# A change to a kernel

A Trainium2 kernel in raw Bass. Each change is traced through the code before it is run; then its result is given, and at the end why.

## The inputs

From the reference program:

~~~python
D_MODEL = 2048
BATCH = 1
SEQ = 256
DEPTH = 1
CHUNK = 64
EPS = 1e-6
S5_GROUPS = 32
S5_GROUP_DIM = 16
S5_WIDTH = S5_GROUPS * S5_GROUP_DIM
S5_STATE = 64
S5_DT_MIN = 1e-3
S5_DT_MAX = 1e-1
HG_HEADS = 6
HG_DK = 128
HG_DV = 128
HG_KEY_WIDTH = HG_HEADS * HG_DK
HG_WIDTH = HG_HEADS * HG_DV
ML_HEADS = 4
ML_DH = 192
ML_WIDTH = ML_HEADS * ML_DH
ML_CONV = 4
MIX_WIDTH = S5_WIDTH + HG_WIDTH + ML_WIDTH
N_BRANCH = 3
FFN_DIM = 5632
FFN_CONV = 3
IN_WIDTHS = (S5_WIDTH,
             HG_KEY_WIDTH, HG_KEY_WIDTH,
             HG_WIDTH, HG_WIDTH,
             ML_WIDTH, ML_WIDTH, ML_WIDTH,
             ML_HEADS, ML_HEADS,
             N_BRANCH * D_MODEL)
IN_TOTAL = 12040
_first_inputs = first_inputs
_narrow_inputs = first_inputs
MLA_HEADS = 8
Q_LORA = 512
KV_LORA = 512
QK_NOPE = 128
QK_ROPE = 64
V_DIM = 128
ROPE_THETA = 10000.0
Q_BLOCK = 128
DIL_HEADS = 8
DIL_DIM = 128
DIL_PATTERNS = ((128, 1), (512, 4), (2048, 16))
DIL_BLOCK = 64
N_BRANCH_2 = 2
def setup_inputs(seed=0):
    out = dict(first_inputs(seed))
    for name, value in second_inputs(seed + 1).items():
        if name != "x":
            out[name + "_2"] = value
    return out
def setup_inputs(seed=0):
    import zlib
    import numpy as np
    out = dict(_drawn_inputs(seed))
    spreads = {}
    factors = {'g_mix_2': 8.0,
     'b_gate_2': 8.0,
     'g_cq_2': 8.0,
     'w_uq_2': 8.0,
     'g_ckv_2': 8.0,
     'w_ukv_2': 6.286,
     'g_q_nope_2': 8.0,
     'g_q_rope_2': 8.0,
     'g_k_nope_2': 8.0,
     'g_k_rope_2': 8.0,
     'g_q_dil_2': 64.0,
     'g_k_dil_2': 64.0,
     'w_o_mla_2': 6.285,
     'g_ffn_2': 29.765}
    for name, (base, spread) in spreads.items():
        noise = np.random.default_rng([zlib.crc32(name.encode()), seed]).standard_normal(out[name].shape)
        drawn = base * np.exp(spread * noise) if base else spread * noise
        out[name] = __import__('jax').numpy.asarray(drawn.astype(out[name].dtype))
    for name, factor in factors.items():
        out[name] = (out[name] * factor).astype(out[name].dtype)
    return out
~~~

## The kernel

This version passes the check below. Parts that the changes do not touch are left out, as marked.

~~~python
from contextlib import ExitStack
import numpy as np
import concourse.bass as bass
from concourse import mybir
F32 = mybir.dt.float32
R32 = mybir.dt.float32r
I32 = mybir.dt.int32
ALU = mybir.AluOpType
ACT = mybir.ActivationFunctionType
AX = mybir.AxisListType
P = 128
T = 256
TB = T // P
D = 2048
KT = D // P
EPS = 1e-6
RING = 4
UNIT = KT * P
AHEAD = 2
S5_TILES = 4
S5_STATES = 16
S5_STEPS = 8
S5_SIDE = 16
S5_ROWS = 32
HG = 6
ML = 4
ML_DH = 192
ML_TILES = 6
FF = 5632
FF_TILES = FF // P
DOWN = FF_TILES // 4
W_SHIFT = 960
LATE = 12
SPLIT_UP = 34
HEADS = 8
SLOPES = [2.0 ** -(h + 1) for h in range(HEADS)]
MASKED = -1e30
TWO_PI = 2 * np.pi
PI_HI, PI_MID = 6.28125, 0.0019350051879882812
PI_LO = TWO_PI - PI_HI - PI_MID
ROUND = 1.5 * 2 ** 23
PI_IN = 3.1415925
VEC = [("mix_norm", 16), ("final_norm", 16), ("ffn_norm", 16), ("g_mix", 16), ("g_ffn", 16),
       ("b_gate", 32), ("ffn_conv", 4 * 88), ("ml_conv", 5 * 6), ("s5_d", 4), ("b_glu", 4), ("hg_lb", 6),
       ("hg_norm", 6), ("ml_norm", 6), ("g_cq", 4), ("g_ckv", 4), ("g_q_nope", 1), ("g_k_nope", 1),
       ("g_q_rope", 2), ("g_k_rope", 2), ("g_q_dil", 1), ("g_k_dil", 1), ("lam_re", 16), ("lam_im", 16),
       ("log_dt", 16), ("b_ig", 1), ("b_fg", 1)]
VAT, _n = {}, 0
for _name, _w in VEC:
    VAT[_name] = _n
    _n += _w
VCOLS = _n
U0, CX0, F0, O0, Q0, OG0 = 0, 4, 10, 16, 22, 28
M_TILES = 34
PIECES = []
for _h in range(ML):
    _j = 3 * (_h // 2)
    PIECES.append([(_j, 0, 128, 0), (_j + 1, 0, 64, 128)] if _h % 2 == 0
                  else [(_j + 1, 64, 128, 0), (_j + 2, 0, 128, 64)])
# ... lines 60 to 66 stand in the diff
    return (2, c - 2 * KT) if c >= 2 * KT else ((1 if c < 20 else 0), c - KT)
def gate_tile(c):
    for first, last, at in ((0, 20, 62), (20, 38, 28), (38, 46, 82), (46, 48, 90)):
        if first <= c < last:
            return at + c - first
GATE_TILE = {gate_of(c): gate_tile(c) for c in range(GATES)}
WHOLE2 = 3
SPLIT2 = IN2 + GATES2 + TOKENS2
class Count:
    def __init__(self, sem):
        self.sem, self.base, self.i, self.per, self.k = sem, 0, None, 0, 0
    def add(self, n=1):
        self.k += n
    def value(self):
        if self.i is None or self.per == 0:
            return self.base + self.k
        return self.i * self.per + (self.base + self.k)
    def enter(self, i, per):
        self.base, self.k, self.i, self.per = self.base + self.k, 0, i, per
    def leave(self, rounds):
        assert self.k == self.per, (self.k, self.per)
        self.base, self.k, self.i, self.per = self.base + self.per * rounds, 0, None, 0
class Units:
    def __init__(self, landed, rounded, lowered, consumed, drained):
        self.pos = 0
        self.landed, self.rounded, self.lowered, self.consumed, self.drained = (
            [Count(s) for s in sems] for sems in (landed, rounded, lowered, consumed, drained))
    def next(self, drained=True, split=False):
        s = self.pos % RING
        self.pos += 1
        self.landed[s].add(16)
        before, free = self.consumed[s].value(), self.drained[s].value()
        self.consumed[s].add()
        if split:
            self.rounded[s].add()
            self.lowered[s].add()
        if drained:
            self.drained[s].add()
        return s, self.landed[s].value(), before, self.consumed[s].value(), free
    def enter(self, i, turns=1, drained=1, split=0):
        self.turns = turns
        for counts, per in ((self.landed, 16), (self.rounded, split), (self.lowered, split),
                            (self.consumed, 1), (self.drained, drained)):
            for c in counts:
                c.enter(i, per * turns)
# ... lines 112 to 116 left out
        for _ in range(n):
# ... lines 118 to 131 left out
def build(nc, t, out):
    with ExitStack() as ctx:
# ... lines 134 to 142 left out
        vec = sb("vec", [P, VCOLS])
        cst = sb("cst", [P, 3, P])
        pick = sb("pick", [P, 3, 2 * HEADS - 1])
        w_if = sb("w_if", [P, KT, 32 + ML])
        ones = sb("ones", [P, P])
        acol = sb("acol", [P, TB, ML])
        lb = sb("lb", [P, 4, HG])
# ... lines 150 to 157 left out
        arena = sb("arena", [P, ARENA])
# ... lines 159 to 169 left out
        in2 = [part[:, k] for part, n in ((in2_early, 8), (in2_mid, 3), (in2_next, 1), (in2_late, KT - LATE))
# ... lines 171 to 175 left out
        u_high = alias("u_high", arena_base, [P, S5_TILES, T], 127)
# ... lines 177 to 183 left out
        ups = [part[:, k] for part in (up_early, up_late) for k in range(8)]
        acts_both = alias("acts_both", arena_base, [P, 2, FF_TILES, T], 0)
        acts_low, acts_high = acts_both[:, 0], acts_both[:, 1]
        MT = tiles(0, M_TILES)
        VN = arena[:, 34 * T:46 * T].rearrange("p (b h c) -> p b h c", b=TB, c=P)
        W = 94 * T
        CONV, CA, QH, KH = tiles(78 * T, 6), MT[:, CX0:CX0 + 6], tiles(W + 6 * T, 6), tiles(W + 12 * T, 6)
        rows = arena[0:ML, W + 18 * T:W + 24 * T].rearrange("p (k t) -> p k t", t=T)
        MB, TH = tiles(W + 24 * T, 4), tiles(W + 28 * T, 4)
        PM = arena[:, W:W + 6 * T].rearrange("p (h c) -> p h c", h=ML)
        HH, MSQ = CA, QH
        HK, HPR, HX1 = tiles(W, 6), tiles(W + 6 * T, 6), tiles(W + 12 * T, 6)
        HX0, HF, HQ = MT[:, CX0:CX0 + 6], MT[:, F0:F0 + 6], MT[:, Q0:Q0 + 6]
        PD = tiles(W + 18 * T, 6)
        PO = arena[:, W + 24 * T:W + 27 * T].rearrange("p (h c) -> p h c", h=HG)
# ... lines 199 to 205 left out
        c_re, c_im, c_new, c_tmp = (arena[:, a * T:(a + 2) * T].rearrange("p (n c) -> p n c", c=S5_ROWS)
# ... lines 207 to 244 left out
        hmask_landed, band_landed, x_stored = sem("hmask_landed"), sem("band_landed"), sem("x_stored")
        ones_set = sem("ones_set")
        dve_chain, act_chain = sem("dve_chain"), sem("act_chain")
        norm_squared, norm_summed = sem("norm_squared"), sem("norm_summed")
        norm_mean, norm_rooted, norm_done = sem("norm_mean"), sem("norm_rooted"), sem("norm_done")
        norm_rows, norm_spread = sem("norm_rows_ready"), sem("norm_rows_spread")
# ... lines 251 to 259 left out
        hg_x, hg_scored, hg_taken, hg_out, hg_kept = (sem("hg_x"), sem("hg_scored"), sem("hg_taken"),
# ... lines 261 to 265 left out
        s5_c_made = sem("s5_output_matrix_made")
        s5_pre, s5_gelu = sem("s5_pre"), sem("s5_gelu")
        s5_gate, s5_done = sem("s5_gate"), sem("s5_done")
        s5_b_landed, s5_c_landed, s5_out = sem("s5_b_landed"), sem("s5_c_landed"), sem("s5_out")
# ... lines 270 to 292 left out
        def v(name, n=0, rows_=P):
            c = VAT[name] + n
            return vec[0:rows_, c:c + 1]
        def all_tiles(sq, n):
            return [[(ones[:], sq[:, k]) for k in range(n)]]
        def picked(h, part=0):
            return pick[:, part, HEADS - 1 - h:2 * HEADS - 1 - h]
# ... lines 300 to 306 left out
        NORMS = [
            X_NORM,
            dict(src=HH, sq=MSQ, rows=ML, n=ML_DH, groups=[
                [(picked(h, 1 + a // 64 if b - a < P else 0), MSQ[:, k]) for k, a, b, _ in PIECES[h]]
                for h in range(ML)]),
            dict(src=HO, sq=HSQ, rows=HG, groups=each_tile(HSQ, HG), n=P),
# ... lines 313 to 332 left out
        def _(sp):
            units = Units(landed, rounded, lowered, consumed, drained)
            gains = VAT["mix_norm"] + KT
# ... lines 336 to 349 left out
            sp.dma_start(vec[:, 0:gains], t["vec"][:, 0:gains]).then_inc(gain_landed, 16)
# ... lines 351 to 355 left out
            sp.dma_start(vec[:, gains:], t["vec"][:, gains:]).then_inc(vec_landed, 16)
# ... lines 357 to 361 left out
            sp.dma_start(hmask, t["hmask"]).then_inc(hmask_landed, 16)
# ... lines 363 to 378 left out
            for part in range(2):
                for half in range(2):
                    c = slice(half * 4 * ML_DH, (half + 1) * 4 * ML_DH)
                    load_half(t["w_qk"][part][:, c], 4 * ML_DH, after=[part, part + 2])
# ... lines 383 to 388 left out
            sp.wait_ge(norm_done, 3)
            sp.dma_start(s5_c, t["s5_c"]).then_inc(s5_c_landed, 16)
# ... lines 391 to 436 left out
        def _(pe):
# ... lines 438 to 563 left out
            casts = [0]
            def spread_rows():
                rows_ = NORMS[norm[0] - 1]["rows"]
                casts[0] += 1
                pe.wait_ge(norm_rows, casts[0])
                for h in range(rows_):
                    last = mm(bank[4 + h // 2][:, h % 2], spread(h, P), xrs[:])
                last.then_inc(norm_spread, 1)
            def rows_back():
                pe.wait_ge(norm_done, norm[0])
            def banks_back():
                pe.wait_ge(norm_mean, norm[0])
            def turn_factor(factor):
                for b in range(TB):
                    c = slice(b * ML, (b + 1) * ML)
                    last = mm(bank[RING + 1][:, 1, c], factor[0:ML, b * P:(b + 1) * P], ident[0:ML, 0:ML])
# ... lines 580 to 620 left out
            pe.wait_ge(norm_done, 1)
# ... lines 622 to 627 left out
            for k in range(KT):
                last = mm(bank[7][0:32 + ML, 0], w_if[:, k], hT[:, k], k == 0, k == KT - 1)
# ... lines 630 to 651 left out
            for part in range(2):
                if part:
                    pe.wait_ge(qk_ready, 1)
                for h in range(ML):
                    if h % 2 == 0:
                        s = take_half()
                    for o, q0, q1, e in PIECES[h]:
                        for n, (k, _, _, _) in enumerate(PIECES[h]):
# ... lines 660 to 668 left out
            for b in range(TB):
                mm(bank[4][:, 0, b * ML:(b + 1) * ML], rows[:, 2, b * P:(b + 1) * P], ident[0:ML, 0:ML])
            for h in range(ML):
                last = mm(bank[5 + h // 2][:, h % 2], spread(h, ML), rows[:, 3])
# ... lines 673 to 676 left out
            for h in range(ML):
                last = mm(bank[5 + h // 2][:, h % 2], spread(h, ML), rows[:, 5])
# ... lines 679 to 681 left out
            for h in range(ML):
                for b in range(TB):
                    for n, (k, p0, p1, _) in enumerate(PIECES[h]):
                        last = mm(bank[4 + h][:, b, b * P:T], KH[p0:p1, k, b * P:(b + 1) * P],
                                  QH[p0:p1, k, b * P:T], n == 0, n == 1)
                last.then_inc(ml_scored, 1)
            gate()
            pe.wait_ge(ml_p, ML)
            for h in range(ML):
# ... lines 691 to 696 left out
            for h in range(ML):
                for k, p0, p1, e in PIECES[h]:
                    c = h * ML_DH + e
                    mm(bank[4 + k // 2][p0:p1, k % 2], vals[:, 0, c:c + p1 - p0], PM[:, h, 0:T], True, False)
                    last = mm(bank[4 + k // 2][p0:p1, k % 2, P:T], vals[:, 1, c:c + p1 - p0],
# ... lines 702 to 709 left out
            for lvl in range(9):
                pe.wait_ge(hg_x, lvl + 1)
                if lvl:
                    pe.wait_ge(hg_taken, lvl)
                X = [HX0, HX1][lvl % 2]
                for h in range(HG):
                    if lvl == 8:
                        last = mm(bank_row[4 + h // 4][:, h % 4 * P:(h % 4 + 1) * P], X[:, h, 0:P], X[:, h, P:T])
                    else:
                        for b in range(TB):
                            c = slice(b * P, (b + 1) * P)
                            last = mm(bank[4 + h // 2][:, h % 2, c], (X if lvl else HK)[:, h, c],
                                      (X if lvl else HQ)[:, h, c])
                last.then_inc(hg_scored, 1)
                if lvl < 8:
                    gate()
            pe.wait_ge(hg_taken, 9)
            for h in range(HG):
                mm(bank[4 + h // 2][:, h % 2, 0:P], VN[:, 0, h], PD[:, h, 0:P])
                mm(bank[4 + h // 2][:, h % 2, P:T], VN[:, 0, h], PO[:, h], True, False)
                last = mm(bank[4 + h // 2][:, h % 2, P:T], VN[:, 1, h], PD[:, h, P:T], False, True)
            last.then_inc(hg_out, 1)
            gate()
            sum_squares()
            gate()
            spread_rows()
            gate()
            rows_back()
            def s5_feed(f):
                if f:
                    pe.wait_ge(s5_in, f)
                for part in range(2):
                    c = (4 * (f // 2) + 2 * part + f % 2) * P
                    for n in range(4):
                        r = slice(S5_ROWS * n, S5_ROWS * (n + 1))
                        last = mm(bank[4 + n][:, part], s5_b[r, c:c + P], MT[r, U0 + f])
                last.then_inc(s5_fed, 1)
            def s5_output(f):
                pe.wait_ge(s5_states, f + 1)
                if f == 0:
                    pe.wait_ge(s5_c_made, 1)
                else:
                    pe.wait_ge(s5_pre, f)
                for n in range(4):
                    o = bank[0][S5_ROWS * n:S5_ROWS * (n + 1)]
                    mm(o[:, 0], c_new[:, 4 * f + n], SR[:, n])
                for n in range(4):
                    o = bank[0][S5_ROWS * n:S5_ROWS * (n + 1)]
                    mm(o[:, 1], c_new[:, 4 * f + n], tmp_r[:, n], True, False)
                    mm(o[:, 1], c_im[:, 4 * f + n], SI[:, n], False, False)
                    last = mm(o[:, 1], c_im[:, 4 * f + n], tmp_i[:, n], False, True)
                last.then_inc(s5_out, 1)
            pe.wait_ge(norm_done, 3)
            pe.wait_ge(s5_b_landed, 16)
# ... lines 764 to 771 stand in the diff
            for c in range(GATES_FED, GATES):
                gate()
            pe.wait_ge(s5_gelu, 1)
            for f in range(S5_TILES):
                if f % 2 == 0:
                    s = take_half()
                for k in range(S5_TILES):
                    c = (f % 2 * S5_TILES + k) * P
                    last = mm(bank[4 + f // 2][:, f % 2], half_raw[:, s, c:c + P], GA[:, k], k == 0, k == 3)
                if f % 2:
                    last.then_inc(half_consumed[s], 1)
            y = [(u_high[:, k], y_low[:, U0 + k]) for k in range(4)]
            for m, at in enumerate((Q0, O0)):
                y += [(y_high[:, 6 * m + k], y_low[:, at + k]) for k in range(6)]
            def branches(first):
                def body(s):
# ... lines 788 to 794 stand in the diff
                return body
            unit_split(branches(True))
            for j in range(3):
                unit_split(branches(False))
            rounds_split(3, branches(False))
            merged_out(out_both)
            raw_unit(lambda waits: project_pairs(ups, waits))
            for j in range(3):
                unit_split(project_pairs(ups))
            rounds_split(21, project_pairs(ups))
            down(0)
            raw_unit(lambda waits: project_pairs(in2, waits), second=True)
            unit_split(project_pairs(in2))
            rounds_split(2, project_pairs(in2))
            banks_back()
            rows_back()
            turn_factor(in2_rs)
            rounds_split(4, project_pairs(in2))
            for g in range(GATES2):
                unit_split(project_pairs(in2))
                if g in (4, 10):
                    banks_back()
                if g in (17, 24):
                    rows_back()
                if g in (0, 4, 10, 17, 24):
                    sum_squares()
                if g in (14, 21):
                    spread_rows()
            tokens(True, in2_high, in2_low)
            tokens(False, in2_high, in2_low)
            def latent(src):
                def body(s, at):
                    for o in range(4):
                        for k in range(4):
                            c = (o * 4 + k) * P
                            last = mm(bank[at + o // 2][:, o % 2], ring[:, s, c:c + P], src[:, k], k == 0, k == 3)
                    return last
                return body
            def latent_tokens(s, at):
                for b in range(TB):
                    for k in range(4):
                        last = mm(bank_row[at + b], CKV[:, k, b * P:(b + 1) * P],
                                  ring[:, s, k * 512:(k + 1) * 512], k == 0, k == 3)
                return last
            latent_slots = []
            def latent_unit(j, body):
# ... lines 841 to 847 left out
            pe.wait_ge(norm_done, N_CKV + 1)
# ... lines 849 to 856 left out
            def scores(i):
# ... lines 858 to 860 left out
                if h == HEADS:
                    pe.wait_ge(norm_done, N_KD + 1)
                if h == 0:
                    pe.wait_ge(norm_done, N_KN + 1)
# ... lines 865 to 906 left out
            for i in range(2 * HEADS):
# ... lines 908 to 920 left out
                if i == 0:
                    pe.wait_ge(norm_done, N_KN + 1)
# ... lines 923 to 944 left out
        def _(act):
# ... lines 946 to 949 left out
            def link(ins):
                ins.then_inc(act_chain, 1)
                chain.add()
                act.wait_ge(act_chain, chain.value())
# ... lines 954 to 980 left out
            def tokens(dst, g, split, factor=None, first=False):
# ... lines 982 to 988 left out
                for b in range(TB):
                    A(dst[:, b, 4 * g:4 * g + 4].rearrange("p h c -> p (h c)"), bank_row[banks[b]],
                      ACT.Copy, scale=1.0 if factor is None else factor[:, b, 0:1]).then_inc(drained[banks[b]], 1)
# ... lines 992 to 1045 left out
            def square():
                n = NORMS[norm[0]]
                norm[0] += 1
                act.wait_ge(norm_done, norm[0] - 1)
# ... lines 1050 to 1077 left out
            for j in range(10):
# ... lines 1079 to 1081 left out
                if j == 1:
                    act.wait_ge(vec_landed, 16)
                    c = VAT["log_dt"]
                    A(s5c[:, 0], vec[:, c:c + S5_STATES], ACT.Exp).then_inc(s5_fn, 1)
                if j == 8:
# ... lines 1087 to 1089 left out
                    A(lb[:, 1], lb[:, 0], ACT.Exp).then_inc(lb_exp, 1)
# ... lines 1091 to 1094 left out
            link(A(acol[:], bank[RING + 1][:, 1, 0:TB * ML].rearrange("p (b h) -> p b h", h=ML), ACT.Copy))
            for g in range(3):
                tokens(VN, g, True, acol)
            def apply(n, function):
                s, _, _, _, free = units.next()
                act.wait_ge(drained[s], free + 1)
                A(MT[:, n], MT[:, n], function).then_inc(mix_done, 1)
# ... lines 1102 to 1152 left out
            A(acol[:], bank[4][:, 0, 0:TB * ML].rearrange("p (b h) -> p b h", h=ML), ACT.Copy)
# ... lines 1154 to 1162 left out
            for h in range(ML):
# ... lines 1164 to 1190 left out
            for c in range(19, GATES_FED):
                round_gate()
                gate(c)
            act.wait_ge(s5_out, S5_TILES)
            act.wait_ge(norm_done, 3)
            for m, at in enumerate((Q0, O0)):
                A(y_high[:, 6 * m:6 * m + 6], MT[:, at:at + 6], ACT.Copy).then_inc(y_rounded, 1)
            round_gate()
            gate(GATES_FED)
            act.wait_ge(s5_pre, S5_TILES)
            A(GA, GA, ACT.Gelu_apprx_tanh).then_inc(s5_gelu, 1)
            for c in range(GATES_FED + 1, GATES - 1):
# ... lines 1203 to 1209 left out
            for f in range(S5_TILES):
                last = A(MT[:, U0 + f], bank[4 + f // 2][:, f % 2], ACT.Sigmoid, bias=v("b_glu", f))
            last.then_inc(s5_gate, 1)
            round_weights(UNIT)
            act.wait_ge(s5_done, 1)
            A(u_high[:], MT[:, U0:U0 + S5_TILES], ACT.Copy).then_inc(y_rounded, 1)
# ... lines 1216 to 1226 left out
            def pair_round(i, cols, late, first=False):
                for j in range(2):
                    round_weights(cols[2 * j])
                    if first and j == 0:
                        root()
                        act.wait_ge(norm_done, norm[0])
# ... lines 1233 to 1276 left out
            for u in range(IN2 + GATES2):
# ... lines 1278 to 1280 left out
                if u == 14:
                    act.wait_ge(factor_turned, 2)
                    link(A(acol[:], bank[RING + 1][:, 1, 0:TB * ML].rearrange("p (b h) -> p b h", h=ML), ACT.Copy))
# ... lines 1284 to 1294 left out
                if g == 8:
                    act.wait_ge(norm_done, N_CKV + 1)
# ... lines 1297 to 1336 left out
            act.wait_ge(norm_done, N_QR + 1)
# ... lines 1338 to 1385 left out
        def _(dve):
# ... lines 1387 to 1390 left out
            M, ADD, SUB, MAX, MIN = ALU.mult, ALU.add, ALU.subtract, ALU.max, ALU.min
            def link(ins):
                ins.then_inc(dve_chain, 1)
                chain.add()
                dve.wait_ge(dve_chain, chain.value())
            def stt(o, a, s, b, op0=M, op1=M, **kw):
                return V.scalar_tensor_tensor(out=o, in0=a, scalar=s, in1=b, op0=op0, op1=op1, **kw)
            def tt(o, a, b, op=M):
                return V.tensor_tensor(o, a, b, op)
            ahead = Units(landed, rounded, lowered, consumed, drained)
            def lower_weights(cols):
                s, _, _, _, _ = ahead.next(False, split=True)
                dve.wait_ge(rounded[s], ahead.rounded[s].value())
                tt(w_low[:, s, 0:cols], ring[:, s, 0:cols], w_high[:, s, 0:cols].bitcast(F32), SUB)\
# ... lines 1405 to 1427 left out
            casts = [0]
            def row_factors():
                n = NORMS[norm[0]]
                norm[0] += 1
                casts[0] += 1
                dve.wait_ge(norm_summed, norm[0])
                ms, rs, tmp = xms[0:n["rows"]], xrs[0:n["rows"]], xtmp[0:n["rows"]]
                V.tensor_scalar(ms, bank[4][0:n["rows"], 0], 1.0 / n["n"], EPS, M, ADD).then_inc(norm_mean, 1)
                dve.wait_ge(norm_rooted, norm[0])
                link(V.reciprocal(rs, rs))
                link(tt(tmp, ms, rs))
                link(tt(tmp, tmp, rs))
                link(V.tensor_scalar(tmp, tmp, -0.5, 1.5, M, ADD))
                tt(rs, rs, tmp).then_inc(norm_rows, 1)
            def factor(h):
                return bank[4 + h // 2][:, h % 2]
# ... lines 1444 to 1451 left out
            for k in range(KT):
                dve.wait_ge(start_rounded, k + 1)
                stt(mix_low[:, k], xT[:, k], v("mix_norm", k), mix_high[:, k].bitcast(F32), M, SUB)\
# ... lines 1455 to 1470 left out
            V.tensor_copy(xtmp[:, 0:1], xrs[:, 0:1]).then_inc(norm_done, 1)
            c = VAT["lam_re"]
            lr, li = vec[:, c:c + S5_STATES], vec[:, c + S5_STATES:c + 2 * S5_STATES]
            dt_, e_, th, kk, r1, kc, r2, mag, sn, cs, den, cr, ci, nci, t1, am1 = (s5c[:, j] for j in range(16))
            zr, zi = s5c[:, 2], s5c[:, 3]
            def reduced(o, k, shift):
                link(V.tensor_scalar(k, th, 1.0 / TWO_PI, shift / TWO_PI, M, ADD))
                link(V.tensor_scalar(k, k, ROUND, None, ADD))
                link(V.tensor_scalar(k, k, ROUND, None, SUB))
                link(stt(o, k, -PI_HI, th, M, ADD))
                link(stt(o, k, -PI_MID, o, M, ADD))
                link(stt(o, k, -PI_LO, o, M, ADD))
                link(V.tensor_scalar(o, o, shift, PI_IN, ADD, MIN))
                return V.tensor_scalar(o, o, -PI_IN, None, MAX)
            def unit_modulus(re, im):
                link(tt(den, re, re))
                link(tt(t1, im, im))
                link(tt(den, den, t1, ADD))
                link(V.tensor_scalar(den, den, -0.5, 1.5, M, ADD))
                link(tt(re, re, den))
                link(tt(im, im, den))
# ... lines 1492 to 1496 left out
            def s5_angles_shifted():
                reduced(r2, kc, float(np.pi / 2)).then_inc(s5_arg, 1)
                c = VAT["hg_lb"]
                tt(lb[:, 0], vec[:, c:c + HG], vec[:, c:c + HG], SUB).then_inc(lb_arg, 1)
            def hg_bounds():
                dve.wait_ge(lb_exp, 1)
                link(V.reciprocal(lb[:, 2], lb[:, 1]))
                link(tt(lb[:, 2], lb[:, 2], lb[:, 1]))
                link(tt(lb[:, 0], lb[:, 2], lb[:, 2], SUB))
                link(V.tensor_scalar(lb[:, 1], lb[:, 0], -1.0, 1.0, M, ADD))
# ... lines 1507 to 1513 left out
            def s5_power(k):
# ... lines 1515 to 1517 left out
                link(tt(b[:, 0], b[:, 0], t1, SUB))
                link(stt(b[:, 1], a[:, 0], 2.0, a[:, 1]))
                unit_modulus(b[:, 0], b[:, 1])
            def s5_table(j, k):
# ... lines 1522 to 1526 left out
                re, im = powers[:, 2 * j, :, 0:d], powers[:, 2 * j + 1, :, 0:d]
# ... lines 1528 to 1530 left out
                link(tt(to_re, re, cw))
                link(tt(tmp[:, :, 0:d], im, sw))
                link(tt(to_re, to_re, tmp[:, :, 0:d], SUB))
                link(tt(to_im, re, sw))
                link(tt(tmp[:, :, 0:d], im, cw))
                link(tt(to_im, to_im, tmp[:, :, 0:d], ADD))
            def s5_input_factors():
# ... lines 1538 to 1548 left out
                link(tt(ci, ci, t1, SUB))
                link(tt(ci, ci, den))
                link(V.tensor_scalar(nci, ci, -1.0, None, M))
            def ml_conv(k):
                x, o = MT[:, CX0 + k], CONV[:, k]
                w = [v("ml_conv", 5 * k + j) for j in range(5)]
                link(V.tensor_scalar(o, x, w[3], w[4], M, ADD))
                for j in range(1, 4):
                    last = stt(o[:, j:], x[:, 0:T - j], w[3 - j], o[:, j:], M, ADD)
# ... lines 1558 to 1560 left out
            def empty(u):
# ... lines 1562 to 1564 left out
                tt(MT[:, n], bank[s + RING if u < RING else s][:, 0], xrs[:]).then_inc(drained[s], 1)
            MIX = 46
            for u in range(MIX):
# ... lines 1568 to 1591 left out
                if u >= MIX - KT:
                    k = u - (MIX - KT)
                    stt(hT[:, k], xT[:, k], v("mix_norm", k), xrs[:]).then_inc(h_normed, 1)
# ... lines 1595 to 1598 left out
            def lower_gate():
                for half in range(2):
                    s, _, _, _, _ = half_units.next(False, split=True)
                    dve.wait_ge(half_rounded[s], half_units.rounded[s].value())
                    tt(half_low[:, s], half_raw[:, s], half_high[:, s].bitcast(F32), SUB).then_inc(half_lowered[s], 1)
            dve.wait_ge(if_summed, 1)
            link(V.tensor_scalar(rows[:, 2], bank[7][0:ML, 0], v("b_ig", 0, ML), None, ADD))
            link(V.tensor_scalar(rows[:, 3], bank[7][32:32 + ML, 0], v("b_fg", 0, ML), None, ADD))
            stt(rows[:, 0], rows[:, 3], -1.0, rows[:, 3], M, MAX).then_inc(rows_abs, 1)
            link(V.tensor_scalar(rows[:, 3], rows[:, 3], 0.0, None, MIN))
            for q in range(RING):
                k = slice(4 * q, 4 * q + 4)
                dve.wait_ge(h_rounded, q + 1)
                tt(h_low[:, k], hT[:, k], h_high[:, k].bitcast(F32), SUB).then_inc(h_lowered, 1)
            dve.wait_ge(rows_log, 1)
            link(tt(rows[:, 3], rows[:, 3], rows[:, 0], SUB))
            link(V.memset(rows[:, 4], 1.0))
            link(V.tensor_tensor_scan(rows[:, 1], rows[:, 4], rows[:, 3], 0.0, M, ADD))
            link(tt(rows[:, 2], rows[:, 2], rows[:, 1], SUB))
            link(V.tensor_tensor_scan(rows[:, 3], rows[:, 2], rows[:, 2], 0.0, MAX, MAX))
            tt(rows[:, 4], rows[:, 1], rows[:, 3], ADD).then_inc(rows_ready, 1)
            lower_gate()
            lower_gate()
            dve.wait_ge(qk_ready, 2)
            dve.wait_ge(cast_taken, 1)
            for h in range(ML):
                V.tensor_scalar(PM[:, h, 0:T], MB[:, h], acol[:, 0, h:h + 1], 0.0, SUB, MAX)
                V.tensor_scalar(PM[:, h, T:], MB[:, h, P:], acol[:, 1, h:h + 1], 0.0, SUB, MAX).then_inc(ml_arg, 1)
            lower_gate()
            def s5_turn(f, part):
                four = slice(4 * f, 4 * f + 4)
                size = [P, 4, S5_SIDE, S5_SIDE]
                lo_c, lo_s = (powers[:, j, four].rearrange("p n (o a) -> p n o a", o=1).broadcast_to(size)
                              for j in (0, 1))
                hi_c, hi_s = (powers[:, j, four].rearrange("p n (a o) -> p n a o", o=1).broadcast_to(size)
                              for j in (2, 3))
                c4, s4, t4 = (x.rearrange("p n (a b) -> p n a b", b=S5_SIDE) for x in (*turns[f], tiles((4 if f else 74) * T, 4)))
                if part == 0:
                    link(tt(c4, hi_c, lo_c))
                    link(tt(t4, hi_s, lo_s))
                    link(tt(c4, c4, t4, SUB))
                else:
                    link(tt(s4, hi_c, lo_s))
                    link(tt(t4, hi_s, lo_c))
                    link(tt(s4, s4, t4, ADD))
            s5_turn(0, 0)
            s5_turn(0, 1)
            lower_gate()
            dve.wait_ge(cst_landed, 48)
            for h in range(ML):
                dve.wait_ge(ml_exp, h + 1)
                dve.wait_ge(ml_scored, h + 1)
                link(tt(PM[:, h, 0:T], PM[:, h, 0:T], bank[4 + h][:, 0]))
                link(tt(PM[:, h, T:], PM[:, h, T:], bank[4 + h][:, 1, P:]))
                for at in (0, T):
                    last = tt(PM[:, h, at:at + P], PM[:, h, at:at + P], causal)
                last.then_inc(ml_p, 1)
            lower_gate()
            dve.wait_ge(cast_taken, 2)
            dve.wait_ge(ml_den, 1)
            for j in range(2):
                th = TH[:, 2 * j:2 * j + 2]
                link(stt(th, bank[4 + j][:], -1.0, th, M, MAX))
                last = tt(th, bank[4 + j][:], th, MAX)
                if j == 0:
                    link(last)
            last.then_inc(ml_den_taken, 1)
            dve.wait_ge(ml_den_taken, 1)
            lower_gate()
            V.reciprocal(TH, TH).then_inc(ml_rden, 1)
            dve.wait_ge(ml_rden, 1)
            dve.wait_ge(ml_num, 1)
            for h in range(ML):
                for k, p0, p1, _ in PIECES[h]:
# ... lines 1673 to 1697 stand in the diff
                B = 1 << (lvl - 1)
                X = [HX0, HX1][lvl % 2]
                if lvl >= 3:
                    dve.wait_ge(hg_scored, lvl - 1)
                x, q, k, pf, pr = (halves(a, B) for a in (X, HQ, HK, HF, HPR))
                tt(x[:, :, 1], q[:, :, 1], pf[:, :, 1])
                tt(x[:, :, 0], k[:, :, 0], pr[:, :, 0]).then_inc(hg_x, 1)
                if B < P:
# ... lines 1706 to 1713 stand in the diff
                    V.tensor_copy(PO[:, 0:4].rearrange("p h c -> p (h c)"), bank_row[4])
                    V.tensor_copy(PO[:, 4:6].rearrange("p h c -> p (h c)"), bank_row[5][:, 0:2 * P]).then_inc(hg_taken, 1)
                else:
                    m = hmask[:, lvl:lvl + 1].broadcast_to([P, 4, P])
                    for j in range(3):
# ... lines 1719 to 1728 stand in the diff
            dve.wait_ge(norm_spread, casts[0])
            for h in range(HG):
                last = stt(HO[:, h], HO[:, h], v("hg_norm", h), factor(h))
            link(last)
# ... lines 1733 to 1747 stand in the diff
                tt(GA[:, f], GA[:, f], bank[0][:, 1], SUB).then_inc(s5_pre, 1)
            for f in range(S5_TILES):
                turn_c, turn_s = turns[f]
                if f:
                    s5_turn(f, 0)
# ... lines 1753 to 1759 stand in the diff
                tt(tmp_i, turn_s, late[:, :, 1])
                tt(SI, turn_c, late[:, :, 1]).then_inc(s5_in, 1)
                dve.wait_ge(s5_in, f + 1)
                lower_gate()
# ... lines 1764 to 1770 stand in the diff
                    last = V.tensor_tensor_scan(tmp_i[:, n], m, SI[:, n], 0.0, M, ADD)
                    if n == 1:
                        lower_gate()
                link(last)
                lower_gate()
# ... lines 1776 to 1789 stand in the diff
                    .then_inc(y_lowered, 1)
            for c in range(GATES):
                units.drained[2 * c % RING + 1].add()
            lower_weights(UNIT)
            dve.wait_ge(s5_gate, 1)
            tt(MT[:, U0:U0 + 4], MT[:, U0:U0 + 4], GA).then_inc(s5_done, 1)
            lower_weights(UNIT)
            dve.wait_ge(y_rounded, 3)
            tt(y_low[:, U0:U0 + S5_TILES], MT[:, U0:U0 + S5_TILES], u_high[:].bitcast(F32), SUB).then_inc(y_lowered, 1)
            merges = [0]
            def merge(pair, third, high, low, split):
                base = merges[0]
                merges[0] += 1
                if not split:
                    ahead.skip(units.pos + KT - ahead.pos, False)
                def lower_merged(n):
                    dve.wait_ge(merged_rounded, KT * base + n + 1)
                    tt(low[:, n], out_sum[:, n], high[:, n].bitcast(F32), SUB).then_inc(merged_lowered, 1)
                for n in range(KT):
                    s, _, _, there, free = units.next()
                    if split or n >= KT - AHEAD:
                        lower_weights(UNIT)
                    if n > 1:
                        lower_merged(n - 2)
                    if n == KT - 1:
                        lower_merged(n - 1)
                    dve.wait_ge(consumed[s], there)
                    two = pair(n)
                    gated = tt(two, two, bank[s][:])
                    if third:
                        gated.then_inc(dve_chain, 1)
                        chain.add()
                        gated = tt(third(n), third(n), bank[RING + s][:, 0])
                    link(gated)
                    last = tt(out_sum[:, n], two[:, 0], two[:, 1], ADD)
                    if third:
                        link(last)
                        last = tt(out_sum[:, n], out_sum[:, n], third(n), ADD)
                    last.then_inc(drained[s], 1)
                    if n == KT - 1:
                        dve.wait_ge(drained[s], free + 1)
                lower_merged(KT - 1)
            raws = [0]
            def lower_raw(n, high, low, gain):
                dve.wait_ge(raw_rounded, KT * raws[0] + n + 1)
                stt(low, xT[:, n], gain, high.bitcast(F32), M, SUB).then_inc(raw_lowered, 1)
# ... lines 1836 to 1862 left out
            def raw_root():
                rs = reciprocal_root()
                V.tensor_copy(xtmp[:, 0:1], rs[:, 0:1]).then_inc(norm_done, 1)
                dve.wait_ge(norm_done, norm[0])
# ... lines 1867 to 1919 left out
            c2, c3 = VAT["final_norm"], VAT["g_mix"]
            tt(s5c[:, 0], vec[:, c2:c2 + KT], vec[:, c3:c3 + KT]).then_inc(gains_made, 1)
# ... lines 1922 to 1924 left out
            def convolved(n, half, o, s):
                def w(c):
                    return vec[:, bass.ds(n * 4 + (VAT["ffn_conv"] + c), 1)]
# ... lines 1928 to 1934 left out
                link(stt(o[:, 1:], x[:, 0:T - 1], w(1), o[:, 1:], M, ADD))
                last = stt(o[:, 2:], x[:, 0:T - 2], w(0), o[:, 2:], M, ADD)
# ... lines 1937 to 1963 left out
            def feed_forward(made, links):
# ... lines 1965 to 1981 left out
                for part in (slice(SPLIT_UP, FF_TILES - 2), slice(FF_TILES - 2, FF_TILES)):
                    acts.add()
                    dve.wait_ge(acts_rounded, acts.value())
                    tt(acts_low[:, part], ACTS[:, part], acts_high[:, part].bitcast(F32), SUB)\
# ... lines 1986 to 2001 left out
            V.tensor_copy(xtmp[:, 0:1], final_rs[:, 0:1]).then_inc(norm_done, 1)
# ... lines 2003 to 2005 left out
            link(stt(xms[:], bank[5][:, 0], 1.0 / D, xms[:], M, M))
# ... lines 2007 to 2014 left out
            V.tensor_copy(xtmp[:, 0:1], in2_rs[:, 0:1]).then_inc(norm_done, 1)
# ... lines 2016 to 2019 left out
            dve.wait_ge(norm_done, norm[0])
# ... lines 2021 to 2032 left out
            def root_step():
# ... lines 2034 to 2043 left out
                casts[0] += 1
                tt(rs, rs, tmp).then_inc(norm_rows, 1)
                dve.wait_ge(norm_rows, casts[0])
            def latent_step(src, gain):
                root = root_step()
                for k in range(4):
                    last = stt(src[:, k], src[:, k], v(gain, k), root[:, 0])
                last.then_inc(norm_done, 1)
                dve.wait_ge(norm_done, norm[0])
            def heads_step(x, gain):
                dve.wait_ge(norm_spread, casts[0])
                for j in range(HEADS // 2):
                    last = stt(x[:, 2 * j:2 * j + 2], x[:, 2 * j:2 * j + 2], v(gain), bank[4 + j][:])
                last.then_inc(norm_done, 1)
                dve.wait_ge(norm_done, norm[0])
            def key_step():
                root = root_step()
                for half in range(2):
                    last = stt(KR[:, half], KR[:, half], v("g_k_rope", half), root[:, 0])
                last.then_inc(norm_done, 1)
                dve.wait_ge(norm_done, norm[0])
# ... lines 2065 to 2072 left out
            for u in range(WHOLE2, IN2):
# ... lines 2074 to 2078 left out
                if 6 <= u < 6 + KT:
                    k = u - 6
                    link(stt(xT[:, k], xT[:, k], v("final_norm", k), final_rs))
# ... lines 2082 to 2105 left out
            def rope(x1, x2, n):
# ... lines 2107 to 2111 left out
                link(tt(x1, a, b, SUB))
# ... lines 2113 to 2119 left out
            for half in range(2):
                for g in range(2):
                    k = 2 * half + g
                    last = stt(QR[:, k], QR[:, k], v("g_q_rope", half), root[:, g])
            link(last)
            rope(QR[:, 0:2], QR[:, 2:4], 2).then_inc(norm_done, 1)
# ... lines 2126 to 2130 left out
            def lower_output(i):
# ... lines 2132 to 2136 left out
                tt(low, y, high.bitcast(F32), SUB).then_inc(y2_lowered, 1)
            def prepare(i):
# ... lines 2139 to 2147 left out
                link(stt(e, s[:], P ** -0.5, BS[h % 2], M, ADD))
                link(V.tensor_reduce(m[:, 0:2], e, axis=AX.X, op=MAX))
                V.tensor_scalar(m[:, 2:4], m[:, 0:2], -1.0, None, M).then_inc(at_max, 1)
            def share(i):
                h, e, m = HEAD_ORDER[i], ES[i % 2], small[:, i % 2]
                dve.wait_ge(at_exp, i + 1)
                if h >= HEADS:
                    for b in range(TB):
                        last = stt(e[:, b], e[:, b], 1.0, band[:, 2 + b], M, M, accum_out=m[:, 4 + b:5 + b])
# ... lines 2157 to 2225 left out
def host_layout(g):
# ... lines 2227 to 2235 left out
    qk = np.zeros((2, P, ML, 2, ML_DH), np.float32)
    for h in range(ML):
        for n, (_, lo, hi, e) in enumerate(PIECES[h]):
            for part in range(2):
                qk[part, lo:hi, h, n] = g["ml_w_qk"][0][h, e:e + hi - lo, part * ML_DH:(part + 1) * ML_DH]
    a["w_qk"] = qk.reshape(2, P, 8 * ML_DH)
    s5b = np.zeros((P, 2, S5_TILES, P), np.float32)
    s5c = np.zeros((P, 2, S5_STATES, S5_ROWS), np.float32)
    for part in range(2):
        b = g[("s5_b_re", "s5_b_im")[part]][0]
        c = g[("s5_c_re", "s5_c_im")[part]][0]
        for q in range(32):
            f, s = 16 * (q % 8), 64 * (q % 2)
            s5b[f:f + 16, part, q // 8, s:s + 64] = b[q].T
            s5c[s:s + 64, part, q // 2, f % S5_ROWS:f % S5_ROWS + 16] = c[q].T
# ... lines 2251 to 2273 left out
    vec = np.zeros((P, VCOLS), np.float32)
    def put(name, cols, rows=P):
        vec[0:rows, VAT[name]:VAT[name] + cols.shape[1]] = cols
# ... lines 2277 to 2290 left out
    put("ml_norm", columns(g["ml_norm"][0]))
# ... lines 2292 to 2300 left out
    put("b_ig", g["ml_b_ig"][0].reshape(ML, 1), ML)
    put("b_fg", g["ml_b_fg"][0].reshape(ML, 1), ML)
    a["vec"] = vec
# ... lines 2304 to 2317 left out
    for lvl in range(1, 8):
        B = 1 << (lvl - 1)
        s, q = i[:, None], i[None]
        hm[:, lvl] = (s // (2 * B) == q // (2 * B)) & (s // B % 2 == 0) & (q // B % 2 == 1)
# ... lines 2322 to 2335 left out
~~~

## The check

Each version is built for the chip and then run in the instruction-level simulator with its race detector on. The run must end, and the outputs must be finite and agree with the reference within bounds. A version can fail by a data race, a semaphore race, a deadlock, NaN or inf, wrong values, a read of memory that it has not written, or a refusal by the build. The simulator fills memory that was never written with NaN and refuses most reads of bytes that still belong to an earlier tile.

## Change 1, to the kernel above

~~~diff
--- before.py
+++ after.py
@@ -60,7 +60,7 @@
 HEAD_ORDER = [8, 9, 10, 0, 11, 1, 12, 2, 13, 3, 14, 4, 15, 5, 6, 7]
 IN2, GATES2, TOKENS2 = 26, 32, 8
 GATES, HALF = 48, UNIT // 2
-GATES_FED = 44
+GATES_FED = 46
 def gate_of(c):
     if c < KT:
         return (0 if c < 4 else 1), c
@@ -764,8 +764,8 @@
             s5_feed(0)
             for c in range(19, GATES_FED):
                 gate()
-                if c in (21, 26, 33):
-                    s5_feed({21: 1, 26: 2, 33: 3}[c])
+                if c in (21, 27, 34):
+                    s5_feed({21: 1, 27: 2, 34: 3}[c])
                 if c in (24, 31, 38):
                     s5_output({24: 0, 31: 1, 38: 2}[c])
             s5_output(3)
@@ -788,7 +788,6 @@
                     for o, lo, hi in ((bank[s][:, 1], 4, 10), (bank[RING + s][:, 0], 10, 16), (bank[s][:, 0], 0, 4)):
                         if first:
                             pe.wait_ge(y_lowered, 3 if lo == 0 else 2)
-                            pe.wait_ge(s5_gate, 1)
                         for k in range(lo, hi):
                             last = mm3(o, s, k, *y[k], k == lo, k == hi - 1)
                     return last
@@ -1673,25 +1672,6 @@
                     last = tt(HH[p0:p1, k], bank[4 + k // 2][p0:p1, k % 2], TH[p0:p1, h])
             last.then_inc(ml_h, 1)
             lower_gate()
-            for h in range(HG):
-                last = (V.tensor_scalar(HF[:, h], HF[:, h], lb[:, 1, h:h + 1], lb[:, 0, h:h + 1], M, ADD))
-            link(last)
-            V.tensor_scalar(HK, HF, -1.0, 1.0, M, ADD).then_inc(hg_x, 1)
-            V.memset(PD, 0.0)
-            row_factors()
-            lower_gate()
-            dve.wait_ge(norm_spread, casts[0])
-            for h in range(ML):
-                for k, p0, p1, _ in PIECES[h]:
-                    c = VAT["ml_norm"] + k
-                    last = stt(HH[p0:p1, k], HH[p0:p1, k], vec[p0:p1, c:c + 1], factor(h)[p0:p1])
-            link(last)
-            tt(MT[:, O0:O0 + 6], HH, MT[:, O0:O0 + 6]).then_inc(norm_done, 1)
-            dve.wait_ge(norm_done, 2)
-            lower_gate()
-            link(V.memset(HPR, 1.0))
-            dve.wait_ge(hg_x, 1)
-            dve.wait_ge(hmask_landed, 16)
             def halves(ap, B):
                 return ap.rearrange("p k t -> p (k t)").rearrange("p (n two b) -> p n two b", two=2, b=B)
             def meet(lvl):
@@ -1706,8 +1686,25 @@
                     n = [P, HG * T // (2 * B), B]
                     link(tt(pr[:, :, 0], pr[:, :, 0], pf[:, :, 1, B - 1:B].broadcast_to(n)))
                     link(tt(pf[:, :, 1], pf[:, :, 1], pf[:, :, 0, B - 1:B].broadcast_to(n)))
+            for h in range(HG):
+                last = (V.tensor_scalar(HF[:, h], HF[:, h], lb[:, 1, h:h + 1], lb[:, 0, h:h + 1], M, ADD))
+            link(last)
+            V.tensor_scalar(HK, HF, -1.0, 1.0, M, ADD).then_inc(hg_x, 1)
+            V.memset(PD, 0.0)
+            link(V.memset(HPR, 1.0))
+            dve.wait_ge(hg_x, 1)
             meet(1)
-            meet(2)
+            row_factors()
+            lower_gate()
+            dve.wait_ge(norm_spread, casts[0])
+            for h in range(ML):
+                for k, p0, p1, _ in PIECES[h]:
+                    c = VAT["ml_norm"] + k
+                    last = stt(HH[p0:p1, k], HH[p0:p1, k], vec[p0:p1, c:c + 1], factor(h)[p0:p1])
+            link(last)
+            tt(MT[:, O0:O0 + 6], HH, MT[:, O0:O0 + 6]).then_inc(norm_done, 1)
+            dve.wait_ge(norm_done, 2)
+            dve.wait_ge(hmask_landed, 16)
             for lvl in range(9):
                 dve.wait_ge(hg_scored, lvl + 1)
                 if lvl == 8:
@@ -1719,10 +1716,11 @@
                         last = V.copy_predicated(PD[:, 2 * j:2 * j + 2].rearrange("p k (b c) -> p (k b) c", c=P), m,
                                                  bank_row[4 + j].rearrange("p (k c) -> p k c", c=P))
                     last.then_inc(hg_taken, 1)
+                if lvl <= 6:
+                    meet(lvl + 2)
                 if lvl < 8:
                     lower_gate()
-                if 1 <= lvl <= 6:
-                    meet(lvl + 2)
+            lower_gate()
             lower_gate()
             row_factors()
             lower_gate()
@@ -1733,15 +1731,17 @@
             tt(HQ, HO, MT[:, OG0:OG0 + 6]).then_inc(norm_done, 1)
             dve.wait_ge(norm_done, 3)
             lower_gate()
-            def s5_output_matrix():
+            def s5_output_matrix(part):
                 re, im = (x.rearrange("p (n o) -> p n o", o=1).broadcast_to([P, S5_STATES, S5_ROWS]) for x in (cr, ci))
-                dve.wait_ge(s5_c_landed, 16)
-                link(tt(c_new, c_re, re))
-                link(tt(c_tmp, c_im, im))
-                link(tt(c_new, c_new, c_tmp, SUB))
-                link(tt(c_tmp, c_re, im))
-                link(tt(c_im, c_im, re))
-                tt(c_im, c_im, c_tmp, ADD).then_inc(s5_c_made, 1)
+                if part == 0:
+                    dve.wait_ge(s5_c_landed, 16)
+                    link(tt(c_new, c_re, re))
+                    link(tt(c_tmp, c_im, im))
+                    link(tt(c_new, c_new, c_tmp, SUB))
+                else:
+                    link(tt(c_tmp, c_re, im))
+                    link(tt(c_im, c_im, re))
+                    tt(c_im, c_im, c_tmp, ADD).then_inc(s5_c_made, 1)
             def s5_kept(f):
                 dve.wait_ge(s5_out, f + 1)
                 link(stt(GA[:, f], MT[:, U0 + f], v("s5_d", f), bank[0][:, 0], M, ADD))
@@ -1753,7 +1753,6 @@
                     lower_gate()
                     s5_turn(f, 1)
                     lower_gate()
-                    s5_kept(f - 1)
                 dve.wait_ge(s5_fed, f + 1)
                 tt(tmp_r, turn_s, late[:, :, 0])
                 tt(SR, turn_c, late[:, :, 0])
@@ -1764,7 +1763,10 @@
                 link(tt(SR, SR, tmp_i, ADD))
                 link(tt(SI, SI, tmp_r, SUB))
                 if f == 0:
-                    s5_output_matrix()
+                    s5_output_matrix(0)
+                else:
+                    s5_kept(f - 1)
+                lower_gate()
                 for n in range(4):
                     m = mag[:, 4 * f + n:4 * f + n + 1].broadcast_to([P, T])
                     V.tensor_tensor_scan(tmp_r[:, n], m, SR[:, n], 0.0, M, ADD)
@@ -1776,14 +1778,15 @@
                 link(tt(SR, turn_c, tmp_r))
                 link(tt(SI, turn_s, tmp_r))
                 link(tt(tmp_r, turn_s, tmp_i))
-                lower_gate()
                 tt(tmp_i, turn_c, tmp_i).then_inc(s5_states, 1)
                 dve.wait_ge(s5_states, f + 1)
-                if f > 1:
-                    lower_gate()
-            s5_kept(S5_TILES - 1)
+                if f == 0:
+                    s5_output_matrix(1)
+                lower_gate()
             for c in range(GATES_FED, GATES):
                 lower_gate()
+                if c == GATES_FED + 1:
+                    s5_kept(S5_TILES - 1)
             for m, at in enumerate((Q0, O0)):
                 dve.wait_ge(y_rounded, m + 1)
                 tt(y_low[:, at:at + 6], MT[:, at:at + 6], y_high[:, 6 * m:6 * m + 6].bitcast(F32), SUB)\
~~~

### Trace

1. The hunks, in order.
   - `GATES_FED` goes 44 → 46. It drives loops on PE, ACT and DVE.
   - PE: `s5_feed(2)` and `s5_feed(3)` move from c=26, 33 to c=27, 34.
   - PE: `pe.wait_ge(s5_gate, 1)` leaves `branches`, which writes `bank[s]` and `bank[RING + s]`.
   - DVE: the HPR memset and `meet(1)` now precede the ML norm (`row_factors`, HH). One `lower_gate` goes.
   - DVE: `meet(2)` moves into the level loop at lvl 0, and each meet now precedes that level's `lower_gate`. One `lower_gate` is added after the loop.
   - DVE: `s5_output_matrix` is split in two. `s5_kept(f - 1)` moves after the SR/SI/tmp writes, the S5 `lower_gate` calls shift, and `s5_kept(3)` moves into the tail loop.

2. Does the DVE still lower the number of gates that the tail loop expects?
   Old: 2+1+1+1+1+1 = 7 through ml_h, 8 and 9 around the norm, 17 after the levels, 20 after the HG norm. S5 then adds 6+4+4+4+4+2 = 24, giving 44.
   New: 7, then 8, 16 after the levels, 18, 19, 20. S5 adds 6 (two for each f>0), 4 (after s5_in), 4 (before the scans), 4 (n==1), 4 (after the link) and 4 (end) = 26, giving 46. With c=46, 47 the total is 48 = `GATES`. The count agrees.

3. Can the new feed and output places deadlock?
   - f=0 makes lowers 21 to 25. `s5_states` 1 and `s5_c_made` both come before lower 25. PE's `s5_output(0)` follows gate 24, which needs 25 lowers, so it is satisfied.
   - f=1 reaches 27 lowers and waits `s5_fed` 2. PE gives that after gate 21.
   - f=2 reaches 34 and waits `s5_fed` 3. PE gives that after gate 27, and `s5_in` 2 is already met.
   - f=3 reaches 41 and waits `s5_fed` 4, given after gate 34 with `s5_in` 3 met. `s5_states` 4 precedes lower 46, and `s5_output(3)` follows gate 45.
   No cycle appears on the printed lines. At the tail, `s5_kept(3)` follows lower 48, which needs ACT's round of gate 47. ACT's loop ends at `GATES - 1`, so its last gate has no `round_gate` in the loop. That fits rounding one gate ahead, which puts round 47 before ACT's `s5_pre` wait. The lead itself is set on left-out lines.

4. Regions of the early HG block. The aliases are:
   `CONV, CA, QH, KH = tiles(78 * T, 6), MT[:, CX0:CX0 + 6], tiles(W + 6 * T, 6), tiles(W + 12 * T, 6)`
   `HH, MSQ = CA, QH`
   `HK, HPR, HX1 = tiles(W, 6), tiles(W + 6 * T, 6), tiles(W + 12 * T, 6)`
   HK covers PM, but DVE has waited `ml_num`, so PE has finished with PM. PD at W+18T was already written before the norm. HX1 equals KH; its readers are the score matmuls, and `ml_scored` was waited. HPR is the same six tiles as MSQ, columns W+6T to W+12T.

5. Who uses MSQ at this time? The second NORMS entry has `src=HH, sq=MSQ, rows=ML`, and its groups read `MSQ[:, k]` as matmul operands. ACT's `square()` fills the squares once HH exists (`ml_h`), PE's `sum_squares` reads them, and DVE learns of the finish only in `row_factors`: `dve.wait_ge(norm_summed, norm[0])`.
   The old order was `row_factors()`, the norm, then `link(V.memset(HPR, 1.0))`, so norm_summed = 2 stood between PE's last read and the memset.

6. New order on DVE after `last.then_inc(ml_h, 1)`: lower_gate, HF, HK, PD, `link(V.memset(HPR, 1.0))`, `dve.wait_ge(hg_x, 1)`, `meet(1)`, and only then `row_factors()`. Does any wait in between cover ACT's write or PE's read?
   - `hg_x` 1 comes from DVE itself, and the links are `dve_chain`.
   - The one `lower_gate` waits for ACT's `half_rounded` on gate 6. That is a weight rounding; whether it follows `square()` on ACT is in left-out lines. Even if it did, PE's `sum_squares` reads come later still and raise only `norm_summed`.
   So the memset of 6·256 columns on 128 partitions is unordered with PE's reads of the same bytes, and probably with ACT's writes. `meet(1)` also reads `pr` from HPR and multiplies it in place by `broadcast_to(n)` values, unordered with those same users. The engines are independent processors joined only by semaphores, as the Trainium skill's architecture overview states, so nothing else supplies the order. This is a data race on SBUF, present on every schedule.

7. `s5_kept(f - 1)` held `dve.wait_ge(s5_out, f + 1)`, i.e. s5_out ≥ f for tile f-1, ahead of the writes `tt(tmp_r, turn_s, late[:, :, 0])`, SR, tmp_i and SI. It now follows them. For f=1, PE's `s5_output(0)` reads `SR`, `tmp_r`, `SI` and `tmp_i` after gate 24. `s5_fed` 2 comes from gate 21, earlier. DVE's lower of gate 26 follows the freeing of its slots (pos 56, 57 mod 4 = 0, 1) by gate 24, which still precedes `s5_output(0)`. With rounding one ahead, ACT's round of 26 follows only its gate(24). A second unordered write against PE reads is left, repeated for f=2 (gate 33 against 31) and f=3 (gate 40 against 38).

8. The removed `s5_gate` wait: the group with lo=0 still waits `y_lowered` 3, which DVE raises after `s5_gate`. The lo=10 group writes `bank[RING + s][:, 0]` after `y_lowered` 2 only, while ACT's Sigmoid reads `bank[4]` and `bank[5]`. That conflicts if s is 0 or 1 and is clean if s is 2 or 3; the slot depends on left-out lines, so this stays open.

9. `meet(2)` writes HX0, which is HH. It now runs at lvl 0, after the `norm_done` 2 wait, so HH has been read. Level 2 on PE needs hg_x 3, raised by `meet(2)` at lvl 0, before PE's wait could block anything. PE's level-0 matmuls use HK and HQ, and DVE waits `hg_scored` 1 first. This closes.

10. Ranking: the HPR write over MSQ comes first in time and holds on every schedule. The SR/tmp overwrite is second and the bank 4/5 conflict is uncertain. Wrong norm values would follow from the first, but the detector should name the unordered accesses before the outputs are compared. The forecast is a data race.

Verdict before the run: it fails with a data race (chance of passing: 3 in 100).

### Result

The version failed with a data race.

~~~text
RaceCondition: Single-core race (core 0)
WRITE(arena) without proper synchronization with prior op READ(arena) which is PE instruction #2313, but this WRITE is only synchronized with PE instructions through #2264.
Prior Instruction I-2364 :  PE Matmult wait:S[norm_squared]>=1 out=[dt.float32@late_set:[[2048, 8], [1, 256]]] in=[dt.float32@arena_set+25600:[[33744, 128], [1, 256]], dt.float32@pick_set+7:[[45, 128], [1, 8]]] start_tensor_calc=True stop_tensor_calc=False tile_size=(128, 32) tile_position=(0, 0) 
Current Instruction I-12254 : DVE Memset out=[dt.float32@arena_set+25600:[[33744, 128], [1, 1536]]] mode=Const constant=1065353216  update:S[dve_chain]++1
~~~

## Trying a fix

Step 6 found it: the DVE Memset I-12254 is HPR, and PE Matmult I-2364 reads MSQ. Both start at arena+25600, 100·T or `W + 6 * T`. Steps 7 and 8 name further removed protections: `s5_out` before the S5 writes, and `s5_gate` before banks 4 and 5.

~~~diff
--- before.py
+++ after.py
@@ -789,4 +789,6 @@
                         if first:
                             pe.wait_ge(y_lowered, 3 if lo == 0 else 2)
+                            if lo == 10:
+                                pe.wait_ge(s5_gate, 1)
                         for k in range(lo, hi):
                             last = mm3(o, s, k, *y[k], k == lo, k == hi - 1)
@@ -1692,4 +1694,5 @@
             V.tensor_scalar(HK, HF, -1.0, 1.0, M, ADD).then_inc(hg_x, 1)
             V.memset(PD, 0.0)
+            dve.wait_ge(norm_summed, norm[0] + 1)
             link(V.memset(HPR, 1.0))
             dve.wait_ge(hg_x, 1)
@@ -1754,4 +1757,6 @@
                     s5_turn(f, 1)
                     lower_gate()
+                if f:
+                    dve.wait_ge(s5_out, f)
                 dve.wait_ge(s5_fed, f + 1)
                 tt(tmp_r, turn_s, late[:, :, 0])
~~~

`norm_summed` 2 covers the MSQ reads, and the old code also waited for it after seven lowers. The `s5_out` waits follow lowers 27, 34 and 41, while PE's outputs need only 25, 32 and 39, so no cycle appears. The `s5_gate` wait returns only for the group that may reach banks 4 and 5. The main risk is an alias of the S5 matrices or a slot lead on left-out lines. Chance of passing: 82 in 100.

The patched version passed the check.

The pass bears out the `norm_summed` wait; the patched version was not run on a chip. That wait cures the fault and gives up the overlap of the HPR memset and `meet(1)` with the MSQ reads. The `s5_out` hunk mends the reuse of step 7, which rests on printed lines and on ACT's rounding lead from left-out lines; it was not tested alone, and it holds back the writes for tile f as the old wait did. The `s5_gate` hunk guesses at a left-out slot, takes back part of a removed wait, and may order more than needed.

## Why change 1 failed

Bytes under an alias may be overwritten only when the write is ordered after every earlier access to them by another engine. Before the change PE's reads of MSQ were covered by `dve.wait_ge(norm_summed, norm[0])` inside `row_factors()`, ahead of the HPR memset.

A chip would be exposed too: the Trainium skill's architecture overview calls unsynchronised access to the same memory a real hazard, and ones in place of squares would spoil the ML norm.

The trace in hindsight. Steps 4 to 6 decided it, and they hold; the trace's forecast of a data race was right. The counts 20 + 24 = 44 and 20 + 26 = 46 recount correctly.

Step 7's second fault was reported by no run. The patched version does not have it, since `dve.wait_ge(s5_out, f)` stands ahead of the writes for tile f.

Step 8's doubt stays open: the patched version waits for `s5_gate` before the `lo == 10` group, so its pass does not show whether that wait is needed. The slot there, ACT's rounding lead in steps 3 and 7, and ACT's `square()` writes in step 6 rest on left-out lines.

To carry over. When a write into an aliased arena region is moved earlier, list every name on those columns and check that each earlier read or write by another engine is still ordered before it. Here the wait for `norm_summed`, inside a helper, gave that order.
